# A change to a kernel

A Trainium2 kernel in raw Bass. Each change is traced through the code before it is run; then its result is given, and at the end why.

## The inputs

From the reference program:

~~~python
D_MODEL = 1024
BATCH = 1
SEQ = 512
DEPTH = 2
DEC_BATCH = 8
DEC_SEQ = 4
PAST_LEN = 256
PAGE_SIZE = 128
M_HEADS = 4
M_WIDTH = D_MODEL // 2
M_HEAD_DIM = M_WIDTH // M_HEADS
M_CONV = 4
M_CHUNK = 64
HEAD_DIM = 64
N_WIDTH = D_MODEL // 2
N_HEADS = N_WIDTH // HEAD_DIM
N_KV = 2
KV_W = N_KV * HEAD_DIM
CMP_STRIDE = 16
CMP_LEN = 2 * CMP_STRIDE
CMP_HID = 128
SEL_BLOCK = 64
SEL_TOP = 16
WINDOW = 512
Q_BLOCK = 128
ROT_DIM = HEAD_DIM // 4
ROPE_THETA = 500000.0
D_FF = -(-8 * D_MODEL // (3 * 256)) * 256
EPS = 1e-6
NEG = -1e30
TINY = 1e-30
FORCE_SCORE = 1e9
SPLIT_SIZES = (M_WIDTH, M_WIDTH, M_WIDTH, M_HEADS, M_HEADS, N_WIDTH, 6 * KV_W, 3 * N_HEADS, D_MODEL, D_MODEL)
IN_WIDTH = sum(SPLIT_SIZES)
kernel_name = 'hybrid_mlstm_nsa_decoder_step'
~~~

The reference program's inputs, by name, type and shape:

~~~text
x_prompt: float32 [1, 512, 1024]
x_sample: float32 [8, 4, 1024]
cache_kv_pages: float32 [2, 20, 128, 4, 2, 64]
page_table: int32 [8, 2]
cache_win: float32 [2, 8, 256, 2, 2, 64]
state_mlstm_C: float32 [2, 8, 4, 128, 128]
state_mlstm_n: float32 [2, 8, 4, 128]
state_mlstm_m: float32 [2, 8, 4]
state_mlstm_conv: float32 [2, 8, 3, 512]
norm1_g: float32 [2, 1024]
w_in: float32 [2, 1024, 4896]
b_gates: float32 [2, 8]
conv_w: float32 [2, 4, 512]
conv_b: float32 [2, 512]
w_mq: float32 [2, 4, 128, 128]
w_mk: float32 [2, 4, 128, 128]
mlstm_norm_g: float32 [2, 512]
cmp_pe_k: float32 [2, 32, 64]
cmp_pe_v: float32 [2, 32, 64]
cmp_w1_k: float32 [2, 32, 64, 128]
cmp_w2_k: float32 [2, 128, 64]
cmp_w1_v: float32 [2, 32, 64, 128]
cmp_w2_v: float32 [2, 128, 64]
w_branch_a: float32 [2, 512, 1024]
w_branch_b: float32 [2, 512, 1024]
w_out: float32 [2, 1024, 1024]
norm2_g: float32 [2, 1024]
w_ffn_up: float32 [2, 1024, 5632]
w_ffn_down: float32 [2, 2816, 1024]
final_norm_g: float32 [1024]
~~~

## The kernel

This version passes the check below. Parts that the changes do not touch are left out, as marked.

~~~python
from contextlib import ExitStack
import numpy as np
import concourse.bass as bass
from concourse import mybir
ALU = mybir.AluOpType
ACT = mybir.ActivationFunctionType
F32 = mybir.dt.float32
I32 = mybir.dt.int32
F32R = mybir.dt.float32r
AX = mybir.AxisListType
P = 128
DEPTH, D, SEQ, DECB, DECT, PAST, PAGE = 2, 1024, 512, 8, 4, 256, 128
KC = D // P
NS = DECB * DECT
N = SEQ + NS
NHALF = N // 2
MH, MD = 4, 128
NH, NKV, HD = 8, 2, 64
R = NH // NKV
CONV = 4
STRIDE, CLEN, HID = 16, 32, 128
NFF = 2816 // P
TT = SEQ // P
NPG = PAST // PAGE
EPS, NEG, TINY = 1e-6, -1e30, 1e-30
RAW = SEQ + DECB * PAST
NBLK = RAW // STRIDE
RC = NBLK + 2
NCP = SEQ // STRIDE - 1
PBLK = SEQ // STRIDE
# ... lines 31 to 38 stand in the diff
         + [u for f in range(2) for u in
# ... lines 40 to 44 left out
GROUPS = ([("n1", 0)] + [("tm", i) for i in range(TT + 1)] + [("u", m) for m in range(4)] + [("if", 0)]
# ... lines 46 to 52 stand in the diff
             [(w, m) for m in range(f * NFH, (f + 1) * NFH) for w in ("fg", "fu")] + [("dn", f * KC + m) for m in range(KC)]])
GROUP = {key: n for n, key in enumerate(GROUPS)}
CORE_AT = GROUP[("mn", 0)]
ATTN_AT = GROUP[("ga", 0)]
SPLITS = [key for key in UNITS if key[0] in ("ga", "gb", "out", "fg", "fu", "dn")]
SPLIT = {key: n for n, key in enumerate(SPLITS)}
SRING = 3
def columns(spec):
    at, out = 0, {}
    for name, width in spec:
# ... lines 63 to 65 left out
SMALL, SMALL_W = columns([("n1g", KC), ("n2g", KC), ("mng", MH), ("cw", 4 * CONV), ("cb", 4), ("wmq", MH * MD),
# ... lines 67 to 73 left out
MIX, MIX_W = arena([("upad", 4 * UW), ("cT", 4 * N), ("ctmp", 2 * N), ("qm", MH * N), ("km", MH * N),
                    ("vtm", (TT + 1) * 512), ("kw", (TT + 1) * 512), ("C", 2 * DECB * MD), ("vb", DECB * MD),
                    ("rows", 4 * N + 64)])
CORE, CORE_W = arena([("gbc", 2 * N), ("enm", 2 * N), ("int", 2 * NS), ("E", 2 * 512), ("St", 2 * 512),
# ... lines 78 to 84 stand in the diff
                        ("wh", SRING * UCOLS), ("wl", SRING * UCOLS), ("sg", 2 * N), ("mt", 2 * N), ("t", 2 * N)])
# ... lines 86 to 88 left out
def build_step(nc, xT_in, W_in, small_in, const_in, c0_in, pages_in, table_in, win_in, cwin_in,
               y_out, fm_out, raw_out, knew_out, tm_out, u_out, pC_out, pn_out, m_out, sC_out, oldwin_out):
    with ExitStack() as ctx:
        def sb(name, shape, dt=F32):
            return ctx.enter_context(nc.sbuf_tensor(name, shape, dt))
        def sem(name):
            s = ctx.enter_context(nc.semaphore(name))
            layer_sems.append(s)
            return s
# ... lines 98 to 105 left out
        hbT = slab[:, KC * N + MH * N:MIX_AT].rearrange("p (k n) -> p k n", k=R)
# ... lines 107 to 120 left out
        vkv = sb("vkv", [P, TT + 1, 2 * P])
        gate = sb("gate", [P, TT + 1, NH * 3])
# ... lines 123 to 125 left out
        stat = sb("stat", [P, 16, 2])
        nstat = sb("nstat", [P, MH, 1 + DECB])
        gsel = sb("gsel", [P, 2, 3])
        gtmp = sb("gtmp", [P, 3, NH])
        hbias = sb("hbias", [P, 2])
        table = sb("table", [1, DECB * NPG], I32)
        big = slab[:, MIX_AT:SLAB_W]
        acc = sb("acc", [P, N])
        ps = ctx.enter_context(nc.psum_tensor("ps", [P, 8, 512], F32))
        def cut(lay, name, pattern=None, base=None, **k):
            a, b = lay[name]
            v = (big if base is None else base)[:, a:b]
            return v.rearrange(pattern, **k) if pattern else v
        def con(name, pattern=None, **k):
            return cut(CONST, name, pattern, const, **k)
# ... lines 141 to 163 left out
        raw = cut(NSA, "raw", "p (v l n) -> p v l n", v=2, l=STRIDE)
        knew = cut(NSA, "knew", "p (v n) -> p v n", v=2)
# ... lines 166 to 173 stand in the diff
        kcT = cut(NSA, "kcT")
        vcp = cut(NSA, "vcp")
        vcs = cut(NSA, "vcs")
# ... lines 177 to 192 left out
        def pair(q, cols=NHALF, rows=P):
            s = q % 4
            return ps[0:rows, 2 * s:2 * s + 2, 0:cols]
        def bc(ap, shape):
            return ap.to_broadcast(shape)
        cos, sin, ident = con("cos"), con("sin"), con("ident")
        rot = con("rot")
        sel4 = con("sel4", "p (h n) -> p h n", h=MH)
        cneg = con("cneg", "p (i n) -> p i n", i=TT)
        c01 = con("c01", "p (i n) -> p i n", i=TT)
        nneg = con("nneg", "p (a n) -> p a n", a=2)
        kneg = con("kneg", "p (a n) -> p a n", a=2)
        tsel = con("tsel", "p (a n) -> p a n", a=2)
        unit_landed = [sem(f"unit_landed{s}") for s in range(RING)]
        pair_done = sem("pair_done")
        pair_free = [sem(f"pair_free{s}") for s in range(4)]
# ... lines 209 to 214 stand in the diff
        stored = sem("stored")
# ... lines 216 to 256 left out
        rope_ready = sem("rope_ready")
# ... lines 258 to 260 left out
        qb_ready = sem("qb_ready")
# ... lines 262 to 277 stand in the diff
        with nc.Block() as block:
            @block.sync
            def _(sp):
                sp.dma_start(const[:, :], const_in).then_inc(start_landed, 16)
                sp.dma_start(xT[:, :, :], xT_in).then_inc(start_landed, 16)
                sp.dma_start(table[:, :], table_in).then_inc(start_landed, 16)
                sp.wait_ge(start_landed, 48)
            @block.vector
            def _(dve):
                dve.memset(ones[:, :], 1.0).then_inc(start_step, 1)
# ... lines 288 to 304 stand in the diff
        def unit_used(eng, n):
            kind, m = UNITS[n]
# ... lines 307 to 315 left out
        def split_used(eng, n):
            kind, m = SPLITS[n]
# ... lines 318 to 340 left out
        with nc.Fori(0, DEPTH) as layer:
            with nc.Block() as block:
# ... lines 343 to 359 left out
                def _(pool):
# ... lines 361 to 396 left out
                    pes = sml("pe", "p (v h l) -> p v l h", v=2, h=2)
# ... lines 398 to 423 stand in the diff
                                   raw[:, :, :, 0:PBLK].rearrange("p v l n -> p (v l) n")).then_inc(raw_stored, 16)
                    pool.dma_start(knew_out[bass.ds(layer, 1)].rearrange("l p v n -> (l p) v n"), knew).then_inc(raw_stored, 16)
                    pool.wait_ge(raw_stored, 32)
                    pool.dma_start(winp, win_in[bass.ds(layer, 1)].rearrange("l p (b v j s) -> (l p) b v j s", b=DECB, v=2, j=NPG)).then_inc(win_landed, 16)
                    pool.dma_start(fm_out[bass.ds(layer, 1)].rearrange("l p v n -> (l p) v n"), kT).then_inc(nsa_stored, 16)
                    tmo = tm_out[bass.ds(layer, 1)].rearrange("l p i n -> (l p) i n")
                    pool.dma_start(tmo[:, 0:TT, :], vkv[:, 0:TT, :]).then_inc(nsa_stored, 16)
                    pool.dma_start(tmo[0:NS, TT, :], vkv[0:NS, TT, :]).then_inc(nsa_stored, 16)
                    pool.wait_ge(stored, 32)
                    pool.wait_ge(nsa_stored, 48)
                    pool.wait_ge(win_landed, 16)
                    pool.wait_ge(sel_landed, 16 * DECB * NPG)
                    pool.dma_reset()
                @block.tensor
                def _(pe):
# ... lines 439 to 497 left out
                    def fm(kind, m, src=hT, kcs=KC):
                        product((kind, m), (kind, m), src, kcs).then_inc(pair_done, 1)
# ... lines 500 to 617 left out
                    for h in range(MH):
# ... lines 619 to 622 left out
                            mm = pe.matmul(pair(q)[:, a, :], ones[:, :], sq[:, h % 2, a * NHALF:(a + 1) * NHALF], start=True, stop=True)
# ... lines 624 to 632 stand in the diff
                        for a in range(2):
# ... lines 634 to 640 stand in the diff
# ... lines 641 to 652 left out
                    for g in range(NKV):
                        pe.matmul(ps[0:NCP, 7, g * HD:(g + 1) * HD], hid[:, 1, g, 0:NCP], w2[:, 1, :], start=True, stop=True)
                        mm = pe.matmul(ps[:, 7, P + g * HD:P + (g + 1) * HD], hid[:, 1, g, PBLK:NBLK], w2[:, 1, :], start=True, stop=True)
                    mm.then_inc(cmp_done, 1)
# ... lines 657 to 674 stand in the diff
                            rows = NCP if br == 0 else P
# ... lines 676 to 690 stand in the diff
                                c = (j - j0) * 2 * P
                                if br == 0:
                                    mm = pe.matmul(out, vcp[0:NCP, g * HD:(g + 1) * HD], PT[0:NCP, x % 2, 0:2 * P], start=True, stop=False)
                                else:
# ... lines 695 to 723 stand in the diff
                                past = selp[:, b, :, 0, :] if br == 1 else winp[:, b, 0, :, :]
# ... lines 725 to 764 stand in the diff
                        product(("a", m), ("ab", m), haT, 4).then_inc(pair_done, 1)
                        product(("b", m), ("ab", m), hbT, 4, first=4).then_inc(pair_done, 1)
# ... lines 767 to 785 left out
                def _(act):
                    steps = [0]
                    def link(ins):
                        steps[0] += 1
                        ins.then_inc(act_step, 1)
                        act.wait_ge(act_step, steps[0])
# ... lines 792 to 887 left out
                    for h in range(MH):
# ... lines 889 to 891 left out
                        act.activation(halves(rstd[:, :]), out, ACT.Sqrt, bias=eps[:, :], scale=1.0 / MD).then_inc(free, 1)
# ... lines 893 to 895 left out
# ... lines 896 to 902 stand in the diff
                            act.copy(chunks[:, 0:NHALF // STRIDE, :], out[:, 0, :].rearrange("p (n l) -> p n l", l=STRIDE))
                            act.copy(chunks[:, NHALF // STRIDE:PBLK, :], out[:, 1, 0:SEQ - NHALF].rearrange("p (n l) -> p n l", l=STRIDE))
                            act.copy(knew[:, m, :], out[:, 1, SEQ - NHALF:NHALF]).then_inc(free, 1)
                        else:
                            act.copy(halves(kT[:, m - 2, :]), out).then_inc(free, 1)
                    for v in range(2):
                        act.wait_ge(w1_used, 4 * (v + 1))
                        link(act.copy(hbias[:, v:v + 1], ps[:, 3 * v, NBLK:NBLK + 1]))
                        for g in range(NKV):
                            ins = act.activation(hid[:, v, g, :], ps[:, 3 * v + g, 0:NBLK], ACT.Gelu_apprx_tanh, bias=hbias[:, v:v + 1])
                        ins.then_inc(hid_ready, 1)
                    act.wait_ge(cmp_done, 1)
                    act.copy(kcT, ps[:, 6, 0:NBLK])
# ... lines 916 to 979 stand in the diff
                        act.copy(xh[:, k, :], hT[:, k, :]).then_inc(xh_ready, 1)
# ... lines 981 to 1004 left out
                def _(dve):
                    steps = [0]
                    def link(ins):
                        steps[0] += 1
                        ins.then_inc(dve_step, 1)
                        dve.wait_ge(dve_step, steps[0])
# ... lines 1011 to 1108 left out
                    for k in range(MH * (TT + 1)):
# ... lines 1110 to 1129 left out
                        if j == TT:
# ... lines 1131 to 1136 left out
                            for num, den, en, dst in ((ps[:, 2, :], ps[:, 3, :], enm[:, h % 2, 0:SEQ], qm[:, h, 0:SEQ]),
# ... lines 1138 to 1141 left out
                                ins = dve.tensor_tensor(dst, num, en, ALU.mult)
# ... lines 1143 to 1154 left out
                    for h in range(MH):
                        read_out(dve, ("mn", h))
                        link(dve.reciprocal(rstd[:, :], rstd[:, :]))
# ... lines 1158 to 1242 stand in the diff
                            split_low(k // 2)
# ... lines 1244 to 1374 left out
    b4, g, r, tok = t // 32, t // 16 % 2, t // 4 % 4, t % 4
# ... lines 1376 to 1385 left out
    at = np.cumsum([0, 512, 512, 512, 4, 4, 512, 768, 24, D, D])
    u, v, o, ig, fg, q, kv, ng, ga, gb = (w_in[:, a:b] for a, b in zip(at[:-1], at[1:]))
    kv = kv.reshape(D, 6, P)
# ... lines 1389 to 1396 left out
    gates = np.zeros((D, P), np.float32)
# ... lines 1398 to 1428 left out
        lo, hi = SMALL[name]
# ... lines 1430 to 1448 left out
def kernel(**inputs):
# ... lines 1450 to 1459 left out
    turned = pg[:, :, :, 0:3].transpose(0, 1, 4, 3, 2).reshape(DEPTH, pool, P, 3 * PAGE)
# ... lines 1461 to 1482 left out
    ins, args = {}, []
    for name, v in arrays.items():
        v = np.ascontiguousarray(v)
        ins["in_" + name] = v
        args.append(nc.dram_tensor("in_" + name, v.shape, mybir.dt.from_np(v.dtype), kind="ExternalInput").ap())
# ... lines 1488 to 1492 left out
    fm, tmv = o["fm"], o["tm"]
    ks, kwin = (fm[:, :, n].transpose(0, 2, 1) for n in range(2))
    raw = o["raw"].transpose(0, 2, 4, 3, 1).reshape(DEPTH, 2, SEQ, P)
    raw = np.concatenate([raw, o["knew"].transpose(0, 2, 3, 1)], 2)
# ... lines 1497 to 1499 left out
    rows = np.stack([kc, vc, ks, vs], 2).reshape(DEPTH, N, 4, NKV, HD)
# ... lines 1501 to 1518 left out
~~~

## The check

Each version is built for the chip and then run in the instruction-level simulator with its race detector on. The run must end, and the outputs must be finite and agree with the reference within bounds. A version can fail by a data race, a semaphore race, a deadlock, NaN or inf, wrong values, a read of memory that it has not written, or a refusal by the build. The simulator fills memory that was never written with NaN and refuses most reads of bytes that still belong to an earlier tile.

## Change 1, to the kernel above

~~~diff
--- before.py
+++ after.py
@@ -31,8 +31,11 @@
 SBLK = PAST // STRIDE
 UW = (CONV - 1) + SEQ + DECB * (CONV - 1 + DECT)
 NFH = NFF // 2
+K_ORDER = (2, 3, 0, 1)
+QK_TAIL = [("k", 2), ("rope", 0), ("k", 3), ("rope", 4), ("rope", 1), ("rope", 5), ("k", 0), ("rope", 2), ("rope", 3), ("k", 1)]
+ROPE_ORDER = [n for kind, n in QK_TAIL if kind == "rope"]
 UNITS = ([("tm", k) for k in range(KC)] + [("u", m) for m in range(4)] + [("if", 0)]
-         + [("o", m) for m in range(4)] + [("q", m) for m in range(4)] + [("k", m) for m in range(4)]
+         + [("o", m) for m in range(4)] + [("q", m) for m in range(4)] + [("k", m) for m in K_ORDER]
          + [("w1", n) for n in range(8)]
          + [(w, m) for m in range(KC) for w in ("ga", "gb", "ab")]
          + [("out", m) for m in range(KC)]
@@ -46,7 +49,7 @@
           + [("o", m) for m in range(4)] + [(w, h) for h in range(MH) for w in ("mq", "mk")]
           + [("aw", 0)] + [("kw", i) for i in range(TT + 1)]
           + [("mn", h) for h in range(MH)]
-          + [("q", m) for m in range(4)] + [("k", m) for m in range(4)] + [("rope", n) for n in range(6)]
+          + [("q", m) for m in range(4)] + QK_TAIL
           + [(w, m) for m in range(KC) for w in ("ga", "gb", "a", "b")]
           + [("out", m) for m in range(KC)] + [("n2", 0)]
           + [g for f in range(2) for g in
@@ -78,7 +81,7 @@
                       ("qi", 2 * NS), ("gmask", P), ("pC", MH * MD)])
 assert CORE_W <= 4 * UW + 4 * N + 2 * N
 NSA, NSA_W = arena([("qT", 4 * N), ("qrT", 4 * N), ("kT", 2 * N), ("raw", 2 * STRIDE * RC), ("knew", 2 * NS), ("stage", 4 * 2 * PAGE), ("selp", DECB * 2 * NPG * P),
-                    ("P", 2 * 2 * 512), ("D", 2 * 2 * P), ("PT", 2 * 512), ("qb", 2 * DECB * 32), ("hid", 2 * 2 * NBLK),
+                    ("P", 2 * 2 * 512), ("Pc", P), ("PT", 2 * 512), ("qb", 2 * DECB * 32), ("hid", 2 * 2 * NBLK),
                     ("kcT", NBLK), ("vcp", P), ("vcs", P), ("rtmp", 2 * N)])
 MIX_AT = KC * N + MH * N + R * N
 LATE, LATE_W = columns([("xl", KC * N), ("skip", 8704 - KC * N), ("mh", KC * N), ("ml", KC * N), ("xh", KC * N),
@@ -166,8 +169,8 @@
         stage = cut(NSA, "stage", "p (a v n) -> p a v n", a=4, v=2)
         winp = cut(NSA, "raw")[:, 0:DECB * 2 * NPG * P].rearrange("p (b v j s) -> p b v j s", b=DECB, v=2, j=NPG)
         selp = cut(NSA, "selp", "p (b j v s) -> p b j v s", b=DECB, j=NPG, v=2)
-        Pt = cut(NSA, "P", "p (a r n) -> p a r n", a=2, r=2)
-        Dg = cut(NSA, "D", "p (a r n) -> p a r n", a=2, r=2)
+        Pt = cut(NSA, "P", "p (a n) -> p a n", a=2)
+        Pc = cut(NSA, "Pc")
         PT = cut(NSA, "PT", "p (a n) -> p a n", a=2)
         qb = cut(NSA, "qb", "p (a b m) -> p a b m", a=2, b=DECB)
         hid = cut(NSA, "hid", "p (v g n) -> p v g n", v=2, g=2)
@@ -209,6 +212,7 @@
         small_landed = sem("small_landed")
         page_landed = [sem(f"page_landed{i}") for i in range(4)]
         raw_ready = sem("raw_ready")
+        page_arranged = sem("page_arranged")
         sel_landed = sem("sel_landed")
         win_landed = sem("win_landed")
         c0_landed = [sem(f"c0_landed{s}") for s in range(2)]
@@ -262,16 +266,18 @@
         s_done = sem("s_done")
         max_ready = sem("max_ready")
         exp_done = sem("exp_done")
-        d_ready = sem("d_ready")
+        weight_ready = sem("weight_ready")
+        p_ready = sem("p_ready")
         t_done = sem("t_done")
         t_free = [sem(f"t_free{s}") for s in range(2)]
         o_done = sem("o_done")
         hb_ready = sem("hb_ready")
         gs_done = sem("gs_done")
+        gs_read = sem("gs_read")
         merged_ready = sem("merged_ready")
         dve_step = sem("dve_step")
         act_step = sem("act_step")
-        pool_step = sem("pool_step")
+        qb_cleared = sem("qb_cleared")
         first_sems = len(layer_sems)
         start_landed = ctx.enter_context(nc.semaphore("start_landed"))
         start_step = ctx.enter_context(nc.semaphore("start_step"))
@@ -288,17 +294,38 @@
                 dve.memset(eps[:, :], EPS).then_inc(start_step, 1)
                 dve.wait_ge(start_step, 2)
         STEPS = [(i, g, rp, br) for i in range(TT) for g in range(NKV) for rp in range(2) for br in range(3)]
+        NPROMPT = len(STEPS)
+        STEPS += [(None, hb, None, br) for hb in range(2) for br in range(3)]
+        NSTEP = len(STEPS)
         CHUNKS = []
         for k, (i, g, rp, br) in enumerate(STEPS):
-            for j in range(0, 1 if br == 0 else i + 1, 2):
-                CHUNKS.append((k, j, 1 if br == 0 else min(2, i + 1 - j)))
-        NPC = len(CHUNKS)
-        SSTEPS = [(hb, br) for hb in range(2) for br in range(3)]
-        NSTEP = len(STEPS)
+            for j in range(0, 1 if br == 0 or i is None else i + 1, 2):
+                CHUNKS.append((k, j, 1 if br == 0 else 3 if i is None else min(2, i + 1 - j)))
+        SCORE_BANK = (0, 1, 3)
         def chunks_of(k):
             return [(x, j, nj) for x, (kk, j, nj) in enumerate(CHUNKS) if kk == k]
+        def heads_of(k):
+            return 2 if k < NPROMPT else 1
+        def width_of(k):
+            i, _, _, br = STEPS[k]
+            if i is None:
+                return P if br == 0 else PAST + NS
+            return NCP if br == 0 else (i + 1) * P
+        def score(k):
+            br = STEPS[k][3]
+            if k >= NPROMPT:
+                return ps[:, SCORE_BANK[br], 0:width_of(k)].unsqueeze(1)
+            if br == 0:
+                return ps[:, 0, 0:P].rearrange("p (r n) -> p r n", r=2)[:, :, 0:NCP]
+            return ps[:, SCORE_BANK[br]:SCORE_BANK[br] + 2, 0:width_of(k)]
+        def prob(k):
+            br = STEPS[k][3]
+            if br == 0:
+                return (Pc.unsqueeze(1) if k >= NPROMPT else Pc.rearrange("p (r n) -> p r n", r=2))[:, :, 0:width_of(k)]
+            v = Pt[:, br - 1, :]
+            return (v.unsqueeze(1) if k >= NPROMPT else v.rearrange("p (r n) -> p r n", r=2))[:, :, 0:width_of(k)]
         def evac_on_act(x):
-            return x >= NPC or CHUNKS[x][1] > 0
+            return CHUNKS[x][0] >= NPROMPT or CHUNKS[x][1] > 0 or STEPS[CHUNKS[x][0]][3] == 2
         def read_out(eng, key):
             q = GROUP[key]
             eng.wait_ge(pair_free[q % 4], q // 4 + 1)
@@ -398,26 +425,18 @@
                     for v in range(2):
                         last = pool.tensor_copy(raw[:, v, :, NBLK:NBLK + 2], pes[:, v])
                     last.then_inc(raw_ready, 1)
-                    def arrange(n):
-                        pool.wait_ge(page_landed[n % 4], 16 * (n // 4 + 1))
-                        at = (SEQ + n * PAGE) // STRIDE
-                        for v in range(2):
-                            last = pool.tensor_copy(raw[:, v, :, at:at + PAGE // STRIDE].rearrange("p l n -> p n l"),
-                                                    stage[:, n % 4, v, :].rearrange("p (n l) -> p n l", l=STRIDE))
-                        last.then_inc(raw_ready, 1)
+                    def page_of(n):
+                        page = pool.value_load(table[0:1, n:n + 1], min_val=0, max_val=pages_in.shape[1] - 1)
+                        return pages_in[bass.ds(layer, 1), bass.ds(page, 1)].rearrange("l a p n -> (l a p) n")
                     for n in range(DECB * NPG):
                         if n >= 4:
-                            arrange(n - 4)
-                            pool.wait_ge(raw_ready, n - 2)
+                            pool.wait_ge(page_arranged, n - 3)
+                        pool.dma_start(stage[:, n % 4, :, :], page_of(n)[:, 0:2 * PAGE].rearrange("p (v s) -> p v s", v=2)).then_inc(page_landed[n % 4], 16)
+                    for n in range(DECB * NPG):
                         b, j = divmod(n, NPG)
-                        page = pool.value_load(table[0:1, n:n + 1], min_val=0, max_val=pages_in.shape[1] - 1)
-                        src = pages_in[bass.ds(layer, 1), bass.ds(page, 1)].rearrange("l a p n -> (l a p) n")
-                        pool.dma_start(stage[:, n % 4, :, :], src[:, 0:2 * PAGE].rearrange("p (v s) -> p v s", v=2)).then_inc(page_landed[n % 4], 16)
                         pool.dma_start(selp[:, b, j, :, :],
-                                       src[:, 2 * PAGE:4 * PAGE].rearrange("p (v s) -> p v s", v=2)).then_inc(sel_landed, 16)
-                    for n in range(DECB * NPG - 4, DECB * NPG):
-                        arrange(n)
-                    pool.memset(qb[:, :, :, :], 0.0).then_inc(pool_step, 1)
+                                       page_of(n)[:, 2 * PAGE:4 * PAGE].rearrange("p (v s) -> p v s", v=2)).then_inc(sel_landed, 16)
+                    pool.memset(qb[:, :, :, :], 0.0).then_inc(qb_cleared, 1)
                     pool.wait_ge(w1_used, 8)
                     pool.wait_ge(rope_ready, 6)
                     pool.dma_start(raw_out[bass.ds(layer, 1)].rearrange("l p v i n -> (l p) (v i) n"),
@@ -624,9 +643,10 @@
                         mm.then_inc(pair_done, 1)
                     for m in range(4):
                         fm("q", m)
-                    for m in range(4):
-                        fm("k", m)
-                    for n in range(6):
+                    for kind, n in QK_TAIL:
+                        if kind == "k":
+                            fm("k", n)
+                            continue
                         out = begin(("rope", n))
                         src = qT[:, n, :] if n < 4 else kT[:, n - 4, :]
                         read_out(pe, ("q", n) if n < 4 else ("k", n - 2))
@@ -634,7 +654,8 @@
                             mm = pe.matmul(out[:, a, :], rot, src[:, a * NHALF:(a + 1) * NHALF], start=True, stop=True)
                         mm.then_inc(pair_done, 1)
                     drained(ATTN_AT)
-                    pe.wait_ge(raw_ready, DECB * NPG + 1)
+                    pe.wait_ge(raw_ready, 1)
+                    pe.wait_ge(page_arranged, DECB * NPG)
                     for v in range(2):
                         for u in range(4):
                             w = landed(("w1", 4 * v + u)).rearrange("p (l e) -> p l e", e=HID)
@@ -657,18 +678,17 @@
                     pe.wait_ge(cmp_ready, 1)
                     def att_scores(k):
                         i, g, rp, br = STEPS[k]
-                        if k >= 2:
-                            pe.wait_ge(exp_done, k - 1)
+                        if k >= 3:
+                            pe.wait_ge(exp_done, k - 2)
                         src = qT if br == 0 else qrT
                         keys = kcT[g * HD:(g + 1) * HD, 0:NCP] if br == 0 else kT[g * HD:(g + 1) * HD, br - 1, 0:(i + 1) * P]
-                        width = NCP if br == 0 else (i + 1) * P
                         for r in range(2):
-                            mm = pe.matmul(ps[:, 2 * (k % 2) + r, 0:width], src[g * HD:(g + 1) * HD, 2 * rp + r, i * P:(i + 1) * P], keys,
+                            mm = pe.matmul(score(k)[:, r, :], src[g * HD:(g + 1) * HD, 2 * rp + r, i * P:(i + 1) * P], keys,
                                            start=True, stop=True)
                         mm.then_inc(s_done, 1)
                     def att_turn(k):
                         i, g, rp, br = STEPS[k]
-                        pe.wait_ge(d_ready, k + 1)
+                        pe.wait_ge(p_ready, k + 1)
                         for x, j0, nj in chunks_of(k):
                             if x >= 2:
                                 pe.wait_ge(t_free[x % 2], x // 2)
@@ -676,15 +696,14 @@
                             for j in range(j0, j0 + nj):
                                 for r in range(2):
                                     at = ((j - j0) * 2 + r) * P
-                                    mm = pe.matmul(ps[0:rows, 4 + x % 2, at:at + P], Pt[:, k % 2, r, j * P:j * P + rows], Dg[:, k % 2, r, :],
-                                                   start=True, stop=True)
+                                    mm = pe.transpose(ps[0:rows, 5 + x % 2, at:at + P], prob(k)[:, r, j * P:j * P + rows], ident)
                             mm.then_inc(t_done, 1)
                     def att_out(k):
                         i, g, rp, br = STEPS[k]
                         w = k // 3
-                        if br == 0 and w >= 2:
-                            pe.wait_ge(hb_ready, w - 1)
-                        out = ps[g * HD:(g + 1) * HD, 6 + w % 2, 0:2 * P]
+                        if br == 0 and w >= 1:
+                            pe.wait_ge(hb_ready, w)
+                        out = ps[g * HD:(g + 1) * HD, 7, 0:2 * P]
                         for x, j0, nj in chunks_of(k):
                             pe.wait_ge(t_free[x % 2], x // 2 + 1)
                             for j in range(j0, j0 + nj):
@@ -695,29 +714,18 @@
                                     mm = pe.matmul(out, vkv[:, j, (br - 1) * P + g * HD:(br - 1) * P + (g + 1) * HD], PT[:, x % 2, c:c + 2 * P],
                                                    start=False, stop=(br == 2 and j == i))
                             mm.then_inc(o_done, 1)
-                    att_scores(0)
-                    pe.wait_ge(rope_ready, 6)
-                    for k in range(NSTEP):
-                        if k + 1 < NSTEP:
-                            att_scores(k + 1)
-                        att_turn(k)
-                        att_out(k)
-                    pe.wait_ge(hb_ready, NSTEP // 3)
-                    pe.wait_ge(exp_done, NSTEP)
-                    for hb in range(2):
-                        mm = pe.matmul(ps[:, 3, hb * 24:(hb + 1) * 24], tsel[0:NS, hb, :], gate[0:NS, TT, :], start=True, stop=True)
-                    mm.then_inc(gs_done, 1)
-                    pe.wait_ge(qb_ready, 1)
-                    pe.wait_ge(sel_landed, 16 * DECB * NPG)
-                    def samp_scores(m):
-                        hb, br = SSTEPS[m]
-                        if m >= 2:
-                            pe.wait_ge(exp_done, NSTEP + m - 1)
-                        if br == 2:
+                    def samp_scores(k):
+                        _, hb, _, br = STEPS[k]
+                        pe.wait_ge(exp_done, k - 2)
+                        if br == 0:
+                            pe.wait_ge(qb_ready, 1)
+                        elif br == 1:
+                            pe.wait_ge(sel_landed, 16 * DECB * NPG)
+                        else:
                             pe.wait_ge(win_landed, 16)
                         for b4 in range(4):
                             b = 4 * hb + b4
-                            o = ps[32 * b4:32 * b4 + 32, m % 2, :]
+                            o = ps[32 * b4:32 * b4 + 32, SCORE_BANK[br], :]
                             if br == 0:
                                 mm = pe.matmul(o[:, 0:P], qb[:, 0, b, :], kcT[:, PBLK:NBLK], start=True, stop=True)
                             else:
@@ -725,40 +733,47 @@
                                 pe.matmul(o[:, 0:PAST], qb[:, 1, b, :], past, start=True, stop=True)
                                 mm = pe.matmul(o[:, PAST:PAST + NS], qb[:, 1, b, :], kT[:, br - 1, SEQ:N], start=True, stop=True)
                         mm.then_inc(s_done, 1)
-                    def samp_turn(m):
-                        hb, br = SSTEPS[m]
-                        x = NPC + m
-                        pe.wait_ge(d_ready, NSTEP + m + 1)
+                    def samp_turn(k):
+                        br = STEPS[k][3]
+                        x = chunks_of(k)[0][0]
+                        pe.wait_ge(p_ready, k + 1)
                         pe.wait_ge(t_free[x % 2], x // 2)
                         for j in range(1 if br == 0 else 3):
                             rows = NS if j == 2 else P
-                            mm = pe.matmul(ps[0:rows, 4 + x % 2, j * P:(j + 1) * P], Pt[:, m % 2, 0, j * P:j * P + rows], Dg[:, m % 2, 0, :],
-                                           start=True, stop=True)
+                            mm = pe.transpose(ps[0:rows, 5 + x % 2, j * P:(j + 1) * P], prob(k)[:, 0, j * P:j * P + rows], ident)
                         mm.then_inc(t_done, 1)
-                    def samp_out(m):
-                        hb, br = SSTEPS[m]
-                        x = NPC + m
+                    def samp_out(k):
+                        _, hb, _, br = STEPS[k]
+                        x = chunks_of(k)[0][0]
+                        if br == 0:
+                            pe.wait_ge(hb_ready, k // 3)
                         pe.wait_ge(t_free[x % 2], x // 2 + 1)
-                        bank = 6 + hb
                         if br == 0:
-                            mm = pe.matmul(ps[:, bank, 0:P], vcs, PT[:, x % 2, 0:P], start=True, stop=False)
+                            mm = pe.matmul(ps[:, 7, 0:P], vcs, PT[:, x % 2, 0:P], start=True, stop=False)
                         else:
-                            pe.matmul(ps[:, bank, 0:P], vkv[0:NS, TT, (br - 1) * P:br * P], PT[0:NS, x % 2, 2 * P:3 * P], start=False, stop=False)
+                            pe.matmul(ps[:, 7, 0:P], vkv[0:NS, TT, (br - 1) * P:br * P], PT[0:NS, x % 2, 2 * P:3 * P], start=False, stop=False)
                             for b4 in range(4):
                                 b = 4 * hb + b4
                                 for j in range(NPG):
                                     v = selp[:, b, j, 1, :] if br == 1 else winp[:, b, 1, j, :]
-                                    mm = pe.matmul(ps[:, bank, 32 * b4:32 * b4 + 32], v, PT[:, x % 2, j * P + 32 * b4:j * P + 32 * b4 + 32],
+                                    mm = pe.matmul(ps[:, 7, 32 * b4:32 * b4 + 32], v, PT[:, x % 2, j * P + 32 * b4:j * P + 32 * b4 + 32],
                                                    start=False, stop=(br == 2 and j == NPG - 1 and b4 == 3))
                         mm.then_inc(o_done, 1)
-                    samp_scores(0)
-                    for m in range(6):
-                        if m + 1 < 6:
-                            samp_scores(m + 1)
-                        samp_turn(m)
-                        samp_out(m)
-                    pe.wait_ge(exp_done, NSTEP + 6)
-                    pe.wait_ge(hb_ready, NSTEP // 3 + 2)
+                    for hb in range(2):
+                        mm = pe.matmul(ps[:, 7, hb * 24:(hb + 1) * 24], tsel[0:NS, hb, :], gate[0:NS, TT, :], start=True, stop=True)
+                    mm.then_inc(gs_done, 1)
+                    att_scores(0)
+                    pe.wait_ge(rope_ready, 6)
+                    att_scores(1)
+                    att_scores(2)
+                    pe.wait_ge(gs_read, 1)
+                    for k in range(NSTEP):
+                        (att_turn if k < NPROMPT else samp_turn)(k)
+                        if k + 3 < NSTEP:
+                            (att_scores if k + 3 < NPROMPT else samp_scores)(k + 3)
+                        (att_out if k < NPROMPT else samp_out)(k)
+                    pe.wait_ge(exp_done, NSTEP)
+                    pe.wait_ge(hb_ready, NSTEP // 3)
                     for m in range(KC):
                         product3(("ga", m), ("ga", m), xh, xl, (xl_ready, 0)).then_inc(pair_done, 1)
                         product3(("gb", m), ("gb", m), xh, xl).then_inc(pair_done, 1)
@@ -896,7 +911,7 @@
                     for m in range(4):
                         out, free = done(("q", m))
                         act.activation(halves(qT[:, m, :]), out, ACT.Copy, scale=HD ** -0.5).then_inc(free, 1)
-                    for m in range(4):
+                    for m in K_ORDER:
                         out, free = done(("k", m))
                         if m < 2:
                             chunks = raw[:, m, :, :].rearrange("p l n -> p n l")
@@ -916,64 +931,55 @@
                     act.copy(vcp[0:NCP, :], ps[0:NCP, 7, 0:P])
                     act.copy(vcs, ps[:, 7, P:2 * P]).then_inc(cmp_ready, 1)
                     def att_exp(k):
+                        act.wait_ge(max_ready, k + 1)
+                        if k >= 3:
+                            act.wait_ge(t_done, chunks_of(k - 3)[-1][0] + 1)
+                        total = k >= NPROMPT or STEPS[k][3] > 0
+                        for r in range(heads_of(k)):
+                            ins = act.activation(prob(k)[:, r, :], score(k)[:, r, :], ACT.Exp, bias=stat[:, k % 3, r:r + 1],
+                                                 accum_out=stat[:, 3 + k % 3, r:r + 1] if total else None)
+                        ins.then_inc(exp_done, 1)
+                    def att_scale(k):
+                        act.wait_ge(weight_ready, k + 1)
+                        for r in range(heads_of(k)):
+                            ins = act.activation(prob(k)[:, r, :], prob(k)[:, r, :], ACT.Copy, scale=stat[:, 8 + k % 3, r:r + 1])
+                        ins.then_inc(p_ready, 1)
+                    def outputs(k):
                         i, g, rp, br = STEPS[k]
-                        act.wait_ge(max_ready, k + 1)
-                        if k >= 2:
-                            act.wait_ge(t_done, chunks_of(k - 2)[-1][0] + 1)
-                        width = NCP if br == 0 else (i + 1) * P
-                        for r in range(2):
-                            ins = act.activation(Pt[:, k % 2, r, 0:width], ps[:, 2 * (k % 2) + r, 0:width], ACT.Exp,
-                                                 bias=stat[:, k % 2, r:r + 1],
-                                                 accum_out=None if br == 0 else stat[:, 2 + k % 2, r:r + 1])
-                        ins.then_inc(exp_done, 1)
-                    def evac(x, rows, cols):
-                        act.wait_ge(t_done, x + 1)
-                        if x >= 2:
-                            act.wait_ge(o_done, x - 1)
-                        act.copy(PT[0:rows, x % 2, 0:cols], ps[0:rows, 4 + x % 2, 0:cols]).then_inc(t_free[x % 2], 1)
-                    att_exp(0)
+                        act.wait_ge(o_done, chunks_of(k)[-1][0] + 1)
+                        if k < NPROMPT:
+                            act.copy(hbT[g * HD:(g + 1) * HD, 2 * rp:2 * rp + 2, i * P:(i + 1) * P],
+                                     ps[g * HD:(g + 1) * HD, 7, 0:2 * P].rearrange("p (r t) -> p r t", r=2)).then_inc(hb_ready, 1)
+                        else:
+                            for kv in range(NKV):
+                                o = ps[kv * HD:(kv + 1) * HD, 7, 0:P].rearrange("p (b g r t) -> p b g r t", b=4, g=NKV, r=R)
+                                d = hbT[kv * HD:(kv + 1) * HD, :, SEQ + 16 * g:SEQ + 16 * g + 16].rearrange("p r (b t) -> p b r t", b=4)
+                                for b4 in range(4):
+                                    ins = act.copy(d[:, b4], o[:, b4, kv])
+                            ins.then_inc(hb_ready, 1)
+                    for k in range(3):
+                        att_exp(k)
+                    att_scale(0)
                     for k in range(NSTEP):
                         i, g, rp, br = STEPS[k]
+                        if br == 0 and k:
+                            outputs(k - 1)
                         if k + 1 < NSTEP:
-                            att_exp(k + 1)
+                            att_scale(k + 1)
                         for x, j0, nj in chunks_of(k):
                             if evac_on_act(x):
-                                evac(x, P, nj * 2 * P)
-                        if br == 2:
-                            act.wait_ge(o_done, chunks_of(k)[-1][0] + 1)
-                            act.copy(hbT[g * HD:(g + 1) * HD, 2 * rp:2 * rp + 2, i * P:(i + 1) * P],
-                                     ps[g * HD:(g + 1) * HD, 6 + (k // 3) % 2, 0:2 * P].rearrange("p (r t) -> p r t", r=2)).then_inc(hb_ready, 1)
-                    def samp_exp(m):
-                        hb, br = SSTEPS[m]
-                        act.wait_ge(max_ready, NSTEP + m + 1)
-                        if m >= 2:
-                            act.wait_ge(t_done, NPC + m - 1)
-                        else:
-                            act.wait_ge(t_done, NPC)
-                        width = P if br == 0 else PAST + NS
-                        act.activation(Pt[:, m % 2, 0, 0:width], ps[:, m % 2, 0:width], ACT.Exp, bias=stat[:, m % 2, 0:1],
-                                       accum_out=stat[:, 2 + m % 2, 0:1]).then_inc(exp_done, 1)
-                    samp_exp(0)
-                    for m in range(6):
-                        hb, br = SSTEPS[m]
-                        if m + 1 < 6:
-                            samp_exp(m + 1)
-                        x = NPC + m
-                        if br == 0:
-                            evac(x, P, P)
-                        else:
-                            act.wait_ge(t_done, x + 1)
-                            act.wait_ge(o_done, x - 1)
-                            act.copy(PT[:, x % 2, 0:2 * P], ps[:, 4 + x % 2, 0:2 * P])
-                            act.copy(PT[0:NS, x % 2, 2 * P:3 * P], ps[0:NS, 4 + x % 2, 2 * P:3 * P]).then_inc(t_free[x % 2], 1)
-                        if br == 2:
-                            act.wait_ge(o_done, x + 1)
-                            for g in range(NKV):
-                                o = ps[g * HD:(g + 1) * HD, 6 + hb, 0:P].rearrange("p (b g r t) -> p b g r t", b=4, g=NKV, r=R)
-                                d = hbT[g * HD:(g + 1) * HD, :, SEQ + 16 * hb:SEQ + 16 * hb + 16].rearrange("p r (b t) -> p b r t", b=4)
-                                for b4 in range(4):
-                                    ins = act.copy(d[:, b4], o[:, b4, g])
-                            ins.then_inc(hb_ready, 1)
+                                act.wait_ge(t_done, x + 1)
+                                act.wait_ge(o_done, x - 1)
+                                if k < NPROMPT:
+                                    act.copy(PT[:, x % 2, 0:nj * 2 * P], ps[:, 5 + x % 2, 0:nj * 2 * P]).then_inc(t_free[x % 2], 1)
+                                elif br == 0:
+                                    act.copy(PT[:, x % 2, 0:P], ps[:, 5 + x % 2, 0:P]).then_inc(t_free[x % 2], 1)
+                                else:
+                                    act.copy(PT[:, x % 2, 0:2 * P], ps[:, 5 + x % 2, 0:2 * P])
+                                    act.copy(PT[0:NS, x % 2, 2 * P:3 * P], ps[0:NS, 5 + x % 2, 2 * P:3 * P]).then_inc(t_free[x % 2], 1)
+                        if k + 3 < NSTEP:
+                            att_exp(k + 3)
+                    outputs(NSTEP - 1)
                     for k in range(KC):
                         if k in (0, 2, 4):
                             split_high(k // 2)
@@ -1158,85 +1164,84 @@
                         link(dve.scalar_tensor_tensor(out=qm[:, h, :], in0=qm[:, h, :], scalar=sml("mng")[:, h:h + 1], in1=rstd[:, :],
                                                       op0=ALU.mult, op1=ALU.mult))
                         dve.tensor_tensor(haT[:, h, :], haT[:, h, :], qm[:, h, :], ALU.mult).then_inc(ha_ready, 1)
-                    for n in range(6):
+                    def arrange(n):
+                        dve.wait_ge(page_landed[n % 4], 16 * (n // 4 + 1))
+                        at = (SEQ + n * PAGE) // STRIDE
+                        for v in range(2):
+                            ins = dve.tensor_copy(raw[:, v, :, at:at + PAGE // STRIDE].rearrange("p l n -> p n l"),
+                                                  stage[:, n % 4, v, :].rearrange("p (n l) -> p n l", l=STRIDE))
+                        ins.then_inc(page_arranged, 1)
+                    for n in range(10):
+                        arrange(n)
+                    for turned, n in enumerate(ROPE_ORDER):
                         out, free = done(("rope", n))
                         src = qT[:, n, :] if n < 4 else kT[:, n - 4, :]
                         dst = qrT[:, n, :] if n < 4 else kT[:, n - 4, :]
-                        if n:
-                            dve.wait_ge(rope_ready, n)
+                        if turned:
+                            dve.wait_ge(rope_ready, turned)
                         dve.tensor_tensor(halves(rtmp[:, 0, :]), out, halves(sin), ALU.mult).then_inc(free, 1)
                         link(dve.tensor_tensor(rtmp[:, 1, :], src, cos, ALU.mult))
                         dve.tensor_tensor(dst, rtmp[:, 0, :], rtmp[:, 1, :], ALU.add).then_inc(rope_ready, 1)
-                    dve.wait_ge(rope_ready, 4)
-                    dve.wait_ge(pool_step, 1)
+                        arrange(10 + turned)
+                    dve.wait_ge(rope_ready, 6)
+                    dve.wait_ge(qb_cleared, 1)
                     for a, src in enumerate((qT, qrT)):
                         for g in range(NKV):
                             for r in range(R):
                                 ins = dve.tensor_copy(qb[g * HD:(g + 1) * HD, a, :, g * 16 + r * 4:g * 16 + r * 4 + 4],
                                                       per_seq(src[g * HD:(g + 1) * HD, r, SEQ:N]))
                     ins.then_inc(qb_ready, 1)
+                    dve.wait_ge(gs_done, 1)
+                    for hb in range(2):
+                        gall = ps[:, 7, hb * 24:(hb + 1) * 24].rearrange("p (h b) -> p b h", b=3)
+                        link(dve.tensor_tensor(gtmp[:, :, :], gall, bc(con("rowm").unsqueeze(1), [P, 3, NH]), ALU.mult))
+                        ins = dve.tensor_reduce(gsel[:, hb, :], gtmp[:, :, :], AX.X, ALU.add)
+                        link(ins) if hb == 0 else ins.then_inc(gs_read, 1)
                     def att_max(k):
+                        i, g, _, br = STEPS[k]
+                        dve.wait_ge(s_done, k + 1)
+                        if i is None:
+                            mask, lo = (kneg[:, g, :], 0) if br == 0 else (nneg[:, g, :], PAST)
+                        else:
+                            mask, lo = (cneg[:, i, :], 0) if br == 0 else (con("qneg"), i * P)
+                        t = score(k)[:, :, lo:width_of(k)]
+                        link(dve.tensor_tensor(t, t, bc(mask.unsqueeze(1), [P, heads_of(k), width_of(k) - lo]), ALU.add))
+                        dve.tensor_reduce(stat[:, k % 3, 0:heads_of(k)], score(k), AX.X, ALU.max, negate=True).then_inc(max_ready, 1)
+                    def att_weight(k):
                         i, g, rp, br = STEPS[k]
-                        dve.wait_ge(s_done, k + 1)
-                        b = 2 * (k % 2)
-                        width = NCP if br == 0 else (i + 1) * P
-                        lo = 0 if br == 0 else i * P
-                        mask = cneg[:, i, :] if br == 0 else con("qneg")
-                        link(dve.tensor_tensor(ps[:, b:b + 2, lo:width], ps[:, b:b + 2, lo:width], bc(mask.unsqueeze(1), [P, 2, width - lo]), ALU.add))
-                        dve.tensor_reduce(stat[:, k % 2, :], ps[:, b:b + 2, 0:width], AX.X, ALU.max, negate=True).then_inc(max_ready, 1)
-                    def diagonal(k, heads, total, gates):
-                        link(dve.tensor_scalar(stat[:, 4, 0:heads], total, TINY, None, ALU.max))
-                        link(dve.reciprocal(stat[:, 5, 0:heads], stat[:, 4, 0:heads]))
-                        for r in range(heads):
-                            ins = dve.tensor_scalar(Dg[:, k % 2, r, :], ident, stat[:, 5, r:r + 1], gates[:, r:r + 1], ALU.mult, ALU.mult)
-                        ins.then_inc(d_ready, 1)
-                    def att_diag(k):
-                        i, g, rp, br = STEPS[k]
+                        heads = heads_of(k)
                         dve.wait_ge(exp_done, k + 1)
-                        total = stat[:, 2 + k % 2, :]
-                        if br == 0:
-                            link(dve.tensor_tensor(Pt[:, k % 2, :, 0:NCP], Pt[:, k % 2, :, 0:NCP], bc(c01[:, i, :].unsqueeze(1), [P, 2, NCP]), ALU.mult))
-                            link(dve.tensor_reduce(total, Pt[:, k % 2, :, 0:NCP], AX.X, ALU.add))
-                        if k >= 2:
-                            dve.wait_ge(t_done, chunks_of(k - 2)[-1][0] + 1)
-                        gv = gate[:, i, :].rearrange("p (h b) -> p h b", b=3)
-                        diagonal(k, 2, total, gv[:, g * R + 2 * rp:g * R + 2 * rp + 2, br])
-                    att_max(0)
-                    att_diag(0)
+                        total = stat[:, 3 + k % 3, 0:heads]
+                        if i is not None and br == 0:
+                            link(dve.tensor_tensor(prob(k), prob(k), bc(c01[:, i, :].unsqueeze(1), [P, 2, NCP]), ALU.mult))
+                            link(dve.tensor_reduce(total, prob(k), AX.X, ALU.add))
+                        if k >= 3:
+                            dve.wait_ge(p_ready, k - 2)
+                        if i is None:
+                            dve.wait_ge(gs_read, 1)
+                            gates = gsel[:, g, br:br + 1]
+                        else:
+                            gates = gate[:, i, :].rearrange("p (h b) -> p h b", b=3)[:, g * R + 2 * rp:g * R + 2 * rp + 2, br]
+                        link(dve.tensor_scalar(stat[:, 6, 0:heads], total, TINY, None, ALU.max))
+                        link(dve.reciprocal(stat[:, 7, 0:heads], stat[:, 6, 0:heads]))
+                        dve.tensor_tensor(stat[:, 8 + k % 3, 0:heads], stat[:, 7, 0:heads], gates, ALU.mult).then_inc(weight_ready, 1)
+                    for k in range(3):
+                        att_max(k)
+                    att_weight(0)
+                    att_weight(1)
                     for k in range(NSTEP):
-                        if k + 1 < NSTEP:
-                            att_max(k + 1)
                         for x, j0, nj in chunks_of(k):
                             if not evac_on_act(x):
                                 rows = NCP if STEPS[k][3] == 0 else P
                                 dve.wait_ge(t_done, x + 1)
                                 if x >= 2:
                                     dve.wait_ge(o_done, x - 1)
-                                dve.tensor_copy(PT[0:rows, x % 2, 0:nj * 2 * P], ps[0:rows, 4 + x % 2, 0:nj * 2 * P]).then_inc(t_free[x % 2], 1)
-                        if k + 1 < NSTEP:
-                            att_diag(k + 1)
-                    dve.wait_ge(gs_done, 1)
-                    for hb in range(2):
-                        gall = ps[:, 3, hb * 24:(hb + 1) * 24].rearrange("p (h b) -> p b h", b=3)
-                        link(dve.tensor_tensor(gtmp[:, :, :], gall, bc(con("rowm").unsqueeze(1), [P, 3, NH]), ALU.mult))
-                        link(dve.tensor_reduce(gsel[:, hb, :], gtmp[:, :, :], AX.X, ALU.add))
-                    def samp_max(m):
-                        hb, br = SSTEPS[m]
-                        dve.wait_ge(s_done, NSTEP + m + 1)
-                        width = P if br == 0 else PAST + NS
-                        lo = 0 if br == 0 else PAST
-                        mask = kneg[:, hb, :] if br == 0 else nneg[:, hb, :]
-                        link(dve.tensor_tensor(ps[:, m % 2, lo:width], ps[:, m % 2, lo:width], mask, ALU.add))
-                        dve.tensor_reduce(stat[:, m % 2, 0:1], ps[:, m % 2, 0:width], AX.X, ALU.max, negate=True).then_inc(max_ready, 1)
-                    def samp_diag(m):
-                        hb, br = SSTEPS[m]
-                        dve.wait_ge(exp_done, NSTEP + m + 1)
-                        dve.wait_ge(t_done, NPC + max(m - 1, 0))
-                        diagonal(m, 1, stat[:, 2 + m % 2, 0:1], gsel[:, hb, br:br + 1])
-                    for m in range(6):
-                        samp_max(m)
-                        samp_diag(m)
-                    dve.wait_ge(hb_ready, NSTEP // 3 + 2)
+                                dve.tensor_copy(PT[0:rows, x % 2, 0:nj * 2 * P], ps[0:rows, 5 + x % 2, 0:nj * 2 * P]).then_inc(t_free[x % 2], 1)
+                        if k + 2 < NSTEP:
+                            att_weight(k + 2)
+                        if k + 3 < NSTEP:
+                            att_max(k + 3)
+                    dve.wait_ge(hb_ready, NSTEP // 3)
                     dve.wait_ge(nsa_stored, 48)
                     for k in range(KC):
                         if k in (0, 2, 4):
~~~

### Trace

1. The hunks in order.
 - Constants: K_ORDER (2,3,0,1); QK_TAIL interleaves k and rope; ROPE_ORDER = 0,4,1,5,2,3. UNITS and GROUPS follow.
 - NSA arena: D (512 columns) goes, Pc (128) comes; Pt becomes two rows of 512.
 - Semaphores: page_arranged, weight_ready, p_ready, gs_read, qb_cleared added; d_ready, pool_step dropped.
 - STEPS takes six sample steps; SCORE_BANK (0,1,3), score(), prob(), evac_on_act.
 - Pool: page arranging leaves for DVE; selp loads follow the page loads.
 - PE: QK_TAIL loop; transposes into banks 5 and 6; output in bank 7; scores three ahead.
 - ACT: K_ORDER, exp, scale, outputs. DVE: arrange, ropes, gs, max, weight.

2. Space. The arena shrinks by 384 columns, and `stat` has 16 rows; the used rows are 0-2, 3-5, 6, 7, 8-10. Pt row width 512 split r=2 gives 256 per head. Is that enough? Steps with br>0 have width (i+1)*P, at most TT*P = 512 per head when i=3. `Pt = cut(NSA, "P", "p (a n) -> p a n", a=2)` with P of 2*2*512 = 2048 columns gives n=1024, so 512 per head. Sample width 288 fits. Pc: 2 heads × 64, NCP=31; sample 128 fits.

3. Score banks. br 0 uses bank 0, br 1 banks 1-2, br 2 banks 3-4. Turn banks are 5+x%2, so 5 and 6; output bank 7. In br 0 both heads sit in bank 0 at columns 0 and 64, each start=True: each finishes in one matmul, so the cleared bits of the first head do no harm. Scores of step k+3 reuse the banks of step k (three branches, same br): `pe.wait_ge(exp_done, k - 2)` in step k covers exp of k-3. Closed, and at the sample seam k=24: step 21's exp is 22, and k-2=22.

4. Order of units and groups. PE consumes k units in QK_TAIL order, 2,3,0,1, matching UNITS. GROUPS position fixes the pair slot q%4. The begin() and done() waits are keyed by group: pair_done is one running count in group order, which PE follows. pair_free[q%4] is incremented by the reader, and read_out waits for q//4+1 on it. Slots, with base s = GROUP[("q",0)] taken mod 4 as offset 0: q0..q3 0-3, k2 4, rope0 5, k3 6, rope4 7, rope1 8, rope5 9, k0 10, rope2 11, rope3 12, k1 13. Within one slot, readers can differ: slot 1: q1, rope0(5), rope5(9), k1(13). The readers are ACT, DVE, DVE, ACT. Can two frees on one slot be unordered? PE begins 13 only after 9 is freed, and 9 only after 5. Ordered.

5. Rope read-outs on PE. `read_out(pe, ("q", n) ...)` for rope 0 waits q0 evacuated; for rope 4 it waits ("k",2), offset 4, slot 0. Is that satisfied? ACT frees k2 after its copy into kT. DVE for rope 4 reads `kT[:, 0, :]`, written by ACT; done(("rope",4)) follows PE's matmul, which waited for ACT. The transitive chain holds. DVE writes kT in place; PE's matmul for rope 4 read it, complete by pair_done. rtmp reuse: `rope_ready >= turned`, each rope incrementing once, in program order. The arrange between does not touch rtmp.

6. Does DVE's arrange before ropes lock anything? Page loads 0-3 go without a wait; n>=4 waits page_arranged n-3. DVE arranges 0..9 in order, and 10..15 among the ropes. Pool issues loads 4..15 in a loop, each waiting for page_arranged up to 12; DVE reaches arrange(11) (value 12) after rope index 1. PE's ropes depend on ACT and DVE frees only. ACT's k0 copy writes raw columns 0:PBLK, DVE columns 32 onward: disjoint. Pool's earlier write of raw NBLK:NBLK+2 is disjoint also. Raw overlays MIX memory that may serve the mLSTM phase: the region of raw, stage. Previously Pool arranged, after a wait in omitted lines; now DVE writes raw after page_landed, whose DMAs Pool issues after that wait, and DVE follows its own mn work. Raw columns overlay MIX tiles last read by PE, ACT or DVE; the Pool gate precedes the DMA, so page_landed carries that order. Closed as far as printed.

7. page_landed sharing: successive loads of one slot are separated by page_arranged, so no race. Stage reuse is guarded: load n waits n-3 arranged, which means page n-4 is done. The wait on PE `page_arranged, DECB*NPG` = 16 matches 16 increments. raw_ready reaches 1 from Pool only. Raw_out by Pool after w1_used 8.

8. qb: memset by Pool then `qb_cleared`; DVE waits. Pool reaches the memset after the page loop, with no dependence on rope. DVE wait `rope_ready 6` is its own. ACT's qT for all q: done via ropes. qb memory versus MIX tiles: covered by Pool's gate.

9. gs matmul into bank 7 at PE: before that, bank 7 columns 0:256 held vcp/vcs, read by ACT up to cmp_ready, which `pe.wait_ge(cmp_ready, 1)` covers. tsel × gate both start=True in one bank, disjoint columns, single matmuls. DVE reads after gs_done. gs_done is waited after qb work; PE waits `gs_read 1` before step 0's turn. att_out(0) in bank 7 follows. DVE attains gs_read without PE help beyond ropes and the gs matmuls (gs_done), which PE issues before it waits for gs_read. The `link` of the hb 0 reduce precedes hb 1's gtmp write; closed. Score bank 0..4 before: hid read banks 0,1,3,4 and hbias; hid_ready was waited before cmp matmuls. Bank 6 kcT: cmp_ready (copies are in order on ACT's queue, but kcT's copy carries no increment; ACT is strict FIFO and the later instruction's completion is what the passing code relied on). Bank 6 is first written by att_turn(1), long after.

10. Attention loop. PE at k: turn(k), scores(k+3), out(k). Turn(0) needs p_ready 1: ACT exp 0..2, scale(0) needs weight_ready 1; DVE max 0..2 then weight(0), weight(1). s_done 3 arrives from PE upfront. DVE at k=0: evac x=0, which is evac_on_act false (br 0, j=0); waits t_done 1. Then weight(2), max(3): needs s_done 4, after turn(0). ACT at k=0: scale(1) needs weight_ready 2; no evac; att_exp(3) needs max_ready 4 and t_done 1. PE out(0) needs t_free[0] 1 from DVE. At k=2: ACT evac x=2 needs t_done 3, o_done 1. At k=3 ACT: outputs(2) waits o_done 3, given by PE out(2) after scores(5) whose `exp_done 3` holds. PE turn(3) needs p_ready 4: scale(3) is issued by ACT in iteration k=2 before evac x=2, needing weight_ready 4, from DVE iteration k=1 (weight(3)), which needs exp_done 4 = exp(3) from ACT iteration 0. Fine. PE out(3) waits hb_ready 1.

11. Multiple chunks at i=2,3: j0=0 and 2, two chunks. att_turn issues both transposes before out: the second waits `t_free` only for x>=2 at x//2, meaning chunk x-2 was evacuated. With br 1: chunk x DVE waits o_done x-1, chunk x+1 ACT waits o_done x. At iteration k PE's turn for x+1 needs t_free of x-1: step before, evacuated. out(k) follows. No cycle: ACT evac of x+1 needs o_done x, PE out of chunk x-1, prior step's. Scores(k+3) between them needs exp_done k+1: ACT exp(k) was issued at iteration k-3. Fine.

12. Same-engine hazards. Exp writes prob and stat accum; scale reads prob on ACT after `weight_ready`, which follows exp_done via DVE. Stat row 3+k%3 reuse: exp(k+3) accumulates while weight(k) read it: exp(k+3) on ACT follows scale(k), which waited weight_ready k+1. For br 0 prompt DVE writes the total itself: weight(k) row 3; the reduce precedes weight_ready in link. The max for k+3 writes stat row k%3: read as bias by exp(k); DVE max(k+3) waits s_done k+4, PE waited exp_done k+1. Closed. Rows 6 and 7 are rewritten by weight(k+1): row 7 is read by the unlinked final multiply of weight(k), and its writer in weight(k+1) follows a linked instruction on row 6; the wait on dve_step covers the linked one and the multiply ahead of it in DVE's FIFO. Row 6's read completed by link. Row 8+k%3 guards with p_ready k-2.

13. prob in br 0 prompts of Pc: exp(k+3) waits t_done of k. At k=24, Pc is 128 wide over columns both heads used; chunk of 21 turned. Transposes of prompt br 0: `prob(k)[:, r, j*P:j*P+rows]` rows 31. Output ps[0:31, bank, at:at+P] from in [128, 31], identity 128: legal F32 shapes. Sample br 0: rows 128.

14. Sample evac counts: with i None, CHUNKS has one per step (`range(0,1,2)`), nj 3; all on ACT. NSTEP = 54, since 4*2*2*3 = 48, so NPROMPT is 48, not 24; the seam in steps 3 and 13 is k=48, with exp_done 46 and step 45's chunk, same relation. hb_ready reaches 18 = 54//3. samp_out at k=48 waits hb_ready 16, matching outputs(47). t_free increments: x%2 alternates in x, engines mix on one semaphore: t_free[s] chunk x by DVE, x+2 by ACT. ACT for x+2 waits t_done x+3, whose turn waited t_free of x. Ordered.

15. Semaphore waits outside: `pe.wait_ge(sel_landed, 256)` in samp_scores(49); win_landed: Pool's winp load overlays raw after raw_stored 32 and w1_used 8. Pool now issues 16 selp DMAs as before. Deadlock on Pool: rope_ready 6 available. DVE's raw reads none later. winp overwrites arranged raw: w1_used covers PE's reads.

16. Bank conflicts. In br 0 bank 0, ACT exp reads while DVE adds masks to another bank; DVE max(k+3) touches bank of k's br after exp_done. Bank 7: ACT outputs read after o_done of the last chunk, PE's next write waits hb_ready. PE's sub-quadrant g*HD rows the same. Evacuation of bank 5+x%2 against the transpose into it: t_free. Final groups ("ga",0) reuse all pairs after exp_done 54, hb_ready 18; turn banks were read under t_free waited by out. gs in bank 7 versus the q and k pair slot (banks 6-7): `drained(ATTN_AT)` stands earlier.

17. The accumulation start flag. Prompt out: br 0 start=True, later start=False with stop at the end; samples write br 0 full 128 columns with start=True. Bits cover columns 0:P; later matmuls accumulate. The bank is single-group now. Numerics: scaling P before the transpose equals the former diagonal product. The masks: sample br 0 kneg indexed by hb, which is g in STEPS: `kneg[:, g, :]`. Gates `gsel[:, g, br:br+1]`, hb = g. Weights right.

18. The riskiest access is DVE's write into the raw and stage overlay now made by DVE, closed by page_landed after Pool's gate. Second is the unlinked row 7 reuse, separated by linked instructions. No fault was found; the forecast is a pass, with the residue in omitted helper lines.

Verdict before the run: it passes the check (chance of passing: 72 in 100).

### Result

The version passed the check.

## Why change 1 passed

A near version was refused by the build:

~~~text
ValueError: I-1560 (InstTensorCopy): ins[0], tensor 'ps', is in PSUM, which the Pool engine (nc.gpsimd) cannot read or write, and the compiler refuses it. Issue this instruction on nc.vector or nc.scalar, or give it a tensor in SBUF
  line 1493, in kernel: build_step(nc, *args, *(oap[n] for n in ("y", "fm", "raw", "knew", "tm", "u", "pC", "pn", "m", "sC", "oldwin")))
  line 386, in build_step: @block.gpsimd
  line 456, in _: pool.tensor_copy(hbT[g * HD:(g + 1) * HD, 2 * rp:2 * rp + 2, i * P:(i + 1) * P],
~~~

From that version to this one (the hunks that bear on the fault; one other is left out):

~~~diff
--- before.py
+++ after.py
@@ -449,18 +449,4 @@
                     pool.dma_start(tmo[:, 0:TT, :], vkv[:, 0:TT, :]).then_inc(nsa_stored, 16)
                     pool.dma_start(tmo[0:NS, TT, :], vkv[0:NS, TT, :]).then_inc(nsa_stored, 16)
-                    for k in range(NSTEP):
-                        i, g, rp, br = STEPS[k]
-                        if br == 2:
-                            pool.wait_ge(o_done, chunks_of(k)[-1][0] + 1)
-                            if k < NPROMPT:
-                                pool.tensor_copy(hbT[g * HD:(g + 1) * HD, 2 * rp:2 * rp + 2, i * P:(i + 1) * P],
-                                         ps[g * HD:(g + 1) * HD, 7, 0:2 * P].rearrange("p (r t) -> p r t", r=2)).then_inc(hb_ready, 1)
-                            else:
-                                for kv in range(NKV):
-                                    o = ps[kv * HD:(kv + 1) * HD, 7, 0:P].rearrange("p (b g r t) -> p b g r t", b=4, g=NKV, r=R)
-                                    d = hbT[kv * HD:(kv + 1) * HD, :, SEQ + 16 * g:SEQ + 16 * g + 16].rearrange("p r (b t) -> p b r t", b=4)
-                                    for b4 in range(4):
-                                        ins = pool.tensor_copy(d[:, b4], o[:, b4, kv])
-                                ins.then_inc(hb_ready, 1)
                     pool.wait_ge(stored, 32)
                     pool.wait_ge(nsa_stored, 48)
@@ -959,4 +945,17 @@
                             ins = act.activation(prob(k)[:, r, :], prob(k)[:, r, :], ACT.Copy, scale=stat[:, 8 + k % 3, r:r + 1])
                         ins.then_inc(p_ready, 1)
+                    def outputs(k):
+                        i, g, rp, br = STEPS[k]
+                        act.wait_ge(o_done, chunks_of(k)[-1][0] + 1)
+                        if k < NPROMPT:
+                            act.copy(hbT[g * HD:(g + 1) * HD, 2 * rp:2 * rp + 2, i * P:(i + 1) * P],
+                                     ps[g * HD:(g + 1) * HD, 7, 0:2 * P].rearrange("p (r t) -> p r t", r=2)).then_inc(hb_ready, 1)
+                        else:
+                            for kv in range(NKV):
+                                o = ps[kv * HD:(kv + 1) * HD, 7, 0:P].rearrange("p (b g r t) -> p b g r t", b=4, g=NKV, r=R)
+                                d = hbT[kv * HD:(kv + 1) * HD, :, SEQ + 16 * g:SEQ + 16 * g + 16].rearrange("p r (b t) -> p b r t", b=4)
+                                for b4 in range(4):
+                                    ins = act.copy(d[:, b4], o[:, b4, kv])
+                            ins.then_inc(hb_ready, 1)
                     for k in range(3):
                         att_exp(k)
@@ -964,4 +963,6 @@
                     for k in range(NSTEP):
                         i, g, rp, br = STEPS[k]
+                        if br == 0 and k:
+                            outputs(k - 1)
                         if k + 1 < NSTEP:
                             att_scale(k + 1)
@@ -979,5 +980,5 @@
                         if k + 3 < NSTEP:
                             att_exp(k + 3)
-                    act.wait_ge(hb_ready, NSTEP // 3)
+                    outputs(NSTEP - 1)
                     for k in range(KC):
                         if k in (0, 2, 4):
~~~

The easiest break was the evacuation of the attention output in PSUM bank 7. It must be read by an engine that can reach PSUM and released before PE's next start=True write.

In this version `outputs` does it on ACT: `act.copy(hbT[g * HD:(g + 1) * HD, 2 * rp:2 * rp + 2, i * P:(i + 1) * P],` reads `ps` after `act.wait_ge(o_done, chunks_of(k)[-1][0] + 1)` and increments `hb_ready`. PE's `pe.wait_ge(hb_ready, w)` holds the next output.

The near version issued the same copy as `pool.tensor_copy` in the Pool block. The build refused it at `InstTensorCopy`, `ins[0]`, tensor `ps`: the Pool engine cannot read PSUM. The message gives this rule and the Trainium skill's PSUM page agrees.

The difference moves the copies to ACT, as `outputs(k - 1)` at each br 0 step after the first and `outputs(NSTEP - 1)` at the end. No cycle results: ACT waits for o_done 3 in its trip k=3, and PE's `att_out(2)` needs nothing from that trip.

The work moved off Pool, `arrange`, reads only `stage` in SBUF.

The trace in hindsight. The forecast was right. Steps 10 and 16 decided it, by closing the `outputs` order and bank 7's release. No step asked whether the reader of `ps` may touch PSUM; step 16 only says "ACT outputs read after o_done".

False: step 1, "Pt becomes two rows of 512", and step 2's opening "256 per head": 2048 columns over a=2 give 1024, so 512 per head, as step 2 then finds. Steps 3 and 13, "k=24": the seam is k=48 and the earlier chunk belongs to step 45, as step 14 corrects. Step 14, "nj 3": sample br 0 has nj 1. Step 8, "with no dependence on rope": the page loop's last load waits `page_arranged` 12, which DVE's `arrange(11)` raises only after its second rope, as step 6 says; no cycle results, since DVE's ropes do not wait for `qb_cleared`.

Steps 6, 9 and 16 rest partly on left-out lines (Pool's gate, hid_ready, `drained`). The pass settles those doubts for the simulator only; a chip was not run.

To carry over. When a change moves an evacuation between engines, check that each operand's memory is reachable by the new engine (Pool cannot read PSUM), then that its wait and its release of the bank moved with it.
